# A change to a kernel

A Trainium2 kernel in Tile. Each change is traced through the code before it is run; then its result is given, and at the end why.

## The inputs

From the reference program:

~~~python
D_MODEL = 1024
BATCH = 1
SEQ = 1024
DEPTH = 1
ATTN_HEADS = 8
ATTN_KV_HEADS = 2
ATTN_HEAD_DIM = 64
ATTN_GROUP = ATTN_HEADS // ATTN_KV_HEADS
WINDOW = 128
ATTN_BLOCK = WINDOW
ATTN_Q_WIDTH = ATTN_HEADS * ATTN_HEAD_DIM
ATTN_KV_WIDTH = ATTN_KV_HEADS * ATTN_HEAD_DIM
MLSTM_HEADS = 4
MLSTM_QK_DIM = 64
MLSTM_V_DIM = 128
MLSTM_QK_WIDTH = MLSTM_HEADS * MLSTM_QK_DIM
MLSTM_V_WIDTH = MLSTM_HEADS * MLSTM_V_DIM
MLSTM_CHUNK = 128
CONV_WIDTH = 4
D_FF = -(-(8 * D_MODEL) // (3 * 256)) * 256
NORM_EPS = 1e-6
SPLIT_SIZES = (ATTN_Q_WIDTH, ATTN_KV_WIDTH, ATTN_KV_WIDTH,
               2 * MLSTM_QK_WIDTH, MLSTM_V_WIDTH,
               MLSTM_V_WIDTH, MLSTM_HEADS, MLSTM_HEADS,
               D_MODEL, D_MODEL)
IN_WIDTH = sum(SPLIT_SIZES)
kernel_name = "hybrid_swa_sink_alibi_mlstm_gated_swiglu"
_drawn_inputs = setup_inputs
def setup_inputs(seed: int = 0) -> dict:
    key = jax.random.key(seed)
    ks = jax.random.split(key, 20)
    f32 = jnp.float32
    def nrm(k, shape, scale):
        return jax.random.normal(k, shape, f32) * scale
    return {
        "x": nrm(ks[0], (BATCH, SEQ, D_MODEL), 1.0),
        "norm1_g": 1.0 + nrm(ks[1], (DEPTH, D_MODEL), 0.02),
        "w_in": nrm(ks[2], (DEPTH, D_MODEL, IN_WIDTH), D_MODEL ** -0.5),
        "conv_w": nrm(ks[3], (DEPTH, CONV_WIDTH, 2 * MLSTM_QK_WIDTH), CONV_WIDTH ** -0.5),
        "conv_b": nrm(ks[4], (DEPTH, 2 * MLSTM_QK_WIDTH), 0.01),
        "i_bias": nrm(ks[5], (DEPTH, MLSTM_HEADS), 0.1),
        "f_bias": jnp.linspace(3.0, 6.0, MLSTM_HEADS, dtype=f32)[None, :] + nrm(ks[6], (DEPTH, MLSTM_HEADS), 0.1),
        "mlstm_norm_g": 1.0 + nrm(ks[7], (DEPTH, MLSTM_V_WIDTH), 0.02),
        "attn_sinks": nrm(ks[8], (DEPTH, ATTN_HEADS), 0.5),
        "w_attn_branch": nrm(ks[9], (DEPTH, ATTN_Q_WIDTH, D_MODEL), ATTN_Q_WIDTH ** -0.5),
        "w_mlstm_branch": nrm(ks[10], (DEPTH, MLSTM_V_WIDTH, D_MODEL), MLSTM_V_WIDTH ** -0.5),
        "w_out": nrm(ks[11], (DEPTH, D_MODEL, D_MODEL), D_MODEL ** -0.5),
        "norm2_g": 1.0 + nrm(ks[12], (DEPTH, D_MODEL), 0.02),
        "w_ffn_gate": nrm(ks[13], (DEPTH, D_MODEL, D_FF), D_MODEL ** -0.5),
        "w_ffn_up": nrm(ks[14], (DEPTH, D_MODEL, D_FF), D_MODEL ** -0.5),
        "w_ffn_down": nrm(ks[15], (DEPTH, D_FF, D_MODEL), D_FF ** -0.5),
        "final_norm_g": 1.0 + nrm(ks[16], (D_MODEL,), 0.02),
    }
def setup_inputs(seed=0):
    import zlib
    import numpy as np
    out = dict(_drawn_inputs(seed))
    spreads = {}
    factors = {'norm1_g': 3.939,
     'conv_b': 30.729,
     'i_bias': 64.0,
     'mlstm_norm_g': 8.0,
     'attn_sinks': 32.361,
     'norm2_g': 4.062,
     'final_norm_g': 8.167}
    for name, (base, spread) in spreads.items():
        noise = np.random.default_rng([zlib.crc32(name.encode()), seed]).standard_normal(out[name].shape)
        drawn = base * np.exp(spread * noise) if base else spread * noise
        out[name] = __import__('jax').numpy.asarray(drawn.astype(out[name].dtype))
    for name, factor in factors.items():
        out[name] = (out[name] * factor).astype(out[name].dtype)
    return out
~~~

## The kernel

This version passes the check below. Parts that the changes do not touch are left out, as marked.

~~~python
from contextlib import ExitStack
import numpy as np
import concourse.bass as bass
import concourse.tile as tile
from concourse import mybir
from concourse._compat import with_exitstack
F32 = mybir.dt.float32
F32R = mybir.dt.float32r
AF = mybir.ActivationFunctionType
ALU = mybir.AluOpType
PSUM = bass.MemoryType.PSUM
P = 128
S = 1024
D = 1024
FF = 2816
KD = D // P
NF = FF // P
NT = S // P
HALF = 512
EPS = 1e-6
BIG = 3.0e38
BF16 = mybir.dt.bfloat16
C_G1, C_G2, C_G3, C_GM, C_CW, C_CB, C_SINK, C_IB, C_FB, C_SEL, C_HM, C_END = 0, 8, 16, 24, 28, 44, 48, 56, 57, 58, 66, 70
@with_exitstack
def hybrid_block(ctx, tc, xT, xt, par, g3row, cst, abias, w_fm, w_mv, w_br, w_pr, w_dn, out):
    nc = tc.nc
    V, A, G, T = nc.vector, nc.scalar, nc.gpsimd, nc.tensor
    NB, NX = 37, 1032
    cp = ctx.enter_context(tc.tile_pool(name="cp", bufs=1))
    sb = ctx.enter_context(tc.tile_pool(name="sb", bufs=1))
    wp = ctx.enter_context(tc.tile_pool(name="wp", bufs=1))
    wk = ctx.enter_context(tc.tile_pool(name="wk", bufs=3))
    sm = ctx.enter_context(tc.tile_pool(name="sm", bufs=2))
    dr = ctx.enter_context(tc.tile_pool(name="dr", bufs=1, space=bass.MemoryType.DRAM))
    pm = ctx.enter_context(tc.tile_pool(name="pm", bufs=3, space=PSUM))
    ph_a = ExitStack()
    pa = ph_a.enter_context(tc.tile_pool(name="pa", bufs=2, space=PSUM))
    ph_0 = ExitStack()
    p0 = ph_0.enter_context(tc.tile_pool(name="p0", bufs=6))
    def blk(name, dtype=F32, n=1024):
        return sb.tile([P, n], dtype, name=name, tag="blk", bufs=NB)
    def work(name, dtype=F32):
        return wk.tile([P, HALF], dtype, name=name, tag="wk", bufs=3)
    def mm_ps():
        return pm.tile([P, HALF], F32, name="mm", tag="mm", bufs=3)
    def sc_ps():
        return pa.tile([P, HALF], F32, name="sc", tag="sc", bufs=2)
    def tp_ps():
        return pa.tile([P, HALF], F32, name="tp", tag="tp", bufs=2)
    def po_ps():
        return pa.tile([P, HALF], F32, name="po", tag="po", bufs=1)
    lo_eng = [V]
    def split(hi, lo, src, eng=V):
        A.activation(hi, src, AF.Copy)
        eng.tensor_tensor(lo, src, hi.bitcast(F32), ALU.subtract)
    def weights(src, nk, w=P):
        return weights_split(weights_load(src, nk * w), nk, w)
    def weights_load(src, n):
        raw = wp.tile([P, n], F32, name="wraw", tag="wraw", bufs=2)
        nc.sync.dma_start(out=raw, in_=src)
        return raw
    def weights_split(raw, nk, w=P, parts_at=None):
# ... lines 63 to 65 left out
        def part(c):
            hi = wp.tile([P, per * w], F32R, name="whi", tag="whi", bufs=5)
            lo = wp.tile([P, per * w], F32R, name="wlo", tag="wlo", bufs=5)
            split(hi, lo, raw[:, c:c + per * w], lo_eng[0])
            parts.append((hi, lo))
        for c in range(0, n, per * w):
            part(c) if parts_at is None else parts_at.append(lambda c=c: part(c))
        def at(k):
            hi, lo = parts[k // per]
            o = (k % per) * w
            return hi[:, o:o + w], lo[:, o:o + w]
        return at
    def product(ps, terms, between=None):
        n = len(terms)
        for i, (ah, al, bh, bl) in enumerate(terms):
            T.matmul(ps, ah, bh, start=(i == 0), stop=False)
            T.matmul(ps, ah, bl, start=False, stop=False)
            T.matmul(ps, al, bh, start=False, stop=(i == n - 1))
            if i == 1 and between:
                between()
    def hs(h):
        return slice(h * HALF, (h + 1) * HALF)
    def proj(wt, act, nk, h, ps=None, between=None):
        ps = mm_ps() if ps is None else ps
        product(ps, [wt(k) + act(k, h) for k in range(nk)], between)
        return ps
    def pv2(b):
        return b.rearrange("p (h t) -> p h t", h=2)
    prm = cp.tile([P, C_END], F32, name="prm")
    nc.sync.dma_start(out=prm, in_=par)
    ones = cp.tile([P, P], F32, name="ones")
    V.memset(ones, 1.0)
    nhalf = cp.tile([P, 8], F32, name="nhalf")
    V.memset(nhalf, -0.5)
    idn = cp.tile([P, P], F32, name="idn")
    msk = cp.tile([P, P], F32, name="msk")
    selr = cp.tile([64, 8], F32R, name="selr")
    nsink = cp.tile([P, 8], F32, name="nsink")
    Rt = cp.tile([P, S], F32, name="Rt")
    rstd1 = cp.tile([P, NT], F32, name="rstd1")
    def rstd_of(dst, ss, n, nt):
        V.tensor_scalar(dst[:, :nt], ss, 1.0 / n, EPS, ALU.mult, ALU.add)
        G.tensor_tensor(dst[:, :nt], dst[:, :nt], nhalf[:, :nt], ALU.pow)
    def rows_of(dst, rs, c0, ps):
        for t in range(4):
            T.matmul(ps[:, t * P:(t + 1) * P], rs[:, c0 + t:c0 + t + 1].to_broadcast([P, P]), idn, start=True, stop=True)
        A.activation(dst, ps, AF.Copy)
    ones_r = cp.tile([P, P], F32R, name="ones_r")
    A.activation(ones_r, ones, AF.Copy)
    warm = po_ps()
    for _ in range(6):
        T.matmul(warm, ones_r, ones_r[:, 0:1].to_broadcast([P, HALF]), start=True, stop=True)
    u, wq = [], [None] * 4
    xrs = [p0.tile([P, S], F32, name="xr", tag="x", bufs=6) for k in range(4)]
    wr = [wp.tile([P, 1024], F32, name="wraw", tag="wraw", bufs=2) for i in range(2)]
    def load(dst, src, *halves):
        for h in halves or (None,):
            c = slice(0, 1024) if h is None else hs(h)
            nc.sync.dma_start(out=dst[:, c], in_=src[:, c])
# ... lines 125 to 136 left out
    for k in range(KD):
# ... lines 138 to 140 left out
        for h, c in enumerate((hs(0), hs(1)) if k < 2 else (slice(0, S),)):
            A.activation(h_[:, c], xr[:, c], AF.Copy, scale=g)
            V.scalar_tensor_tensor(l_[:, c], xr[:, c], g, h_[:, c].bitcast(F32), ALU.mult, ALU.subtract)
            if k == 0:
                todo[h][0]()
# ... lines 146 to 148 left out
        if k + 4 < KD:
            xr = p0.tile([P, S], F32, name="xr", tag="x", bufs=6)
# ... lines 151 to 156 left out
    ss1 = sm.tile([P, 8], F32, name="ss1", bufs=1)
    for t in range(NT):
        x_ = p0.tile([P, S], F32, name="xt", tag="x", bufs=6)
# ... lines 160 to 171 left out
    for i in range(4):
        wt = wq[i] or weights(w_fm[i], KD)
        for h in range(2):
            if i == 3 and h == 1:
                continue
            qps.append(proj(wt, u_, KD, h, banks[2 * i + h]()))
# ... lines 178 to 188 left out
    for h in range(2):
        ps = proj(wt, u_, KD, h)
        kf = work("kf")
        V.tensor_tensor(kf, ps, Rt[:, hs(h)], ALU.mult)
        for g in range(2):
            rows, rest = slice(g * 64, g * 64 + 64), slice(64 - g * 64, 128 - g * 64)
            kh, kl = khl[g][0][:, hs(h)], khl[g][1][:, hs(h)]
            A.activation(kh[rows], kf[rows], AF.Copy)
            A.activation(kh[rest], kf[rows], AF.Copy)
            V.tensor_tensor(kl[rows], kf[rows], kh[rows].bitcast(F32), ALU.subtract)
            V.tensor_copy(kl[rest], kl[rows].bitcast(F32))
    wt = weights(w_fm[5], KD)
    vT = blk("vT")
    vhl = []
    for h in range(2):
        ps = proj(wt, u_, KD, h)
        A.activation(vT[:, hs(h)], ps, AF.Copy)
    def v_tokens(h):
        pt = tp_ps()
# ... lines 208 to 211 left out
        for t in range(4):
            i = h * 4 + t
            A.activation(vf[:, t * P:(t + 1) * P], pt[:, t * P:(t + 1) * P], AF.Copy, scale=rstd1[:, i:i + 1])
        v_ = blk("vhl", F32R).rearrange("p (a b d) -> p a b d", a=8, b=2)
        vf = vf.rearrange("p (a d) -> p a d", a=8)
# ... lines 217 to 219 left out
    ab = sb.tile([P, 2048], BF16, name="ab", tag="blk", bufs=NB)
# ... lines 221 to 224 left out
    pA = ph_a1.enter_context(tc.tile_pool(name="pA", bufs=2))
    o = [[None, None], [None, None]]
    st_a = {}
    def attn_a(n, g):
# ... lines 229 to 232 left out
        sv = pA.tile([P, 4, 256], F32, name="s", bufs=2)
        mx = sm.tile([P, 4], F32, name="mx")
        qs = pA.tile([P, 4, P], F32R, name="qs", bufs=2)
        for p in range(2):
            src, d = pv2(qT[half][p])[rows, :, pos:pos + P], slice(2 * p, 2 * p + 2)
            A.activation(qs[rows, d], src, AF.Copy)
            G.tensor_tensor(qs[rest, d], src, qs[rows, d].bitcast(F32), ALU.subtract)
        for p in range(2):
            ps = sc_ps()
# ... lines 242 to 251 left out
        nm = sm.tile([P, 4], F32, name="nm")
        V.scalar_tensor_tensor(nm, mx, -1.0, nsink[:, sk], ALU.mult, ALU.min)
        es = sm.tile([P, 4], F32, name="es")
        V.tensor_tensor(es, nm, nsink[:, sk], ALU.subtract)
        den = sm.tile([P, 4], F32, name="den")
        for hh in range(4):
            A.activation(sv[:, hh, c0:256], sv[:, hh, c0:256], AF.Exp, bias=nm[:, hh:hh + 1], scale=1.0,
                         accum_out=den[:, hh:hh + 1])
        A.activation(es, es, AF.Exp)
# ... lines 261 to 265 left out
    def attn_b(n, g):
# ... lines 267 to 269 left out
        sv = st_a.pop((n, g))
        if g == 0 and n % 4 == 0:
            for p in range(2):
                o[half][p] = blk("o")
        pts = {}
        for kb in range(k0, 2):
# ... lines 276 to 278 left out
            hi = pA.tile([P, HALF], F32R, name="pth", bufs=3)
            lo = pA.tile([P, HALF], F32R, name="ptl", bufs=3)
# ... lines 281 to 283 left out
    def attn_c(n, g):
# ... lines 285 to 289 left out
        for kb in range(k0, 2):
            i = n - 1 + kb
            for e in range(2):
                T.matmul(po, vhl[i // 4][:, (i % 4) * 2 + g], pts[kb][e], start=(kb == k0 and e == 0), stop=(kb == 1 and e == 1))
        ot = pA.tile([64, HALF], F32, name="ot", bufs=1)
        A.activation(ot, po[64:128], AF.Copy)
        for p in range(2):
            V.tensor_tensor(pv2(o[half][p])[rows, :, pos:pos + P], pv2(po[0:64, p * 256:(p + 1) * 256]),
                            pv2(ot[:, p * 256:(p + 1) * 256]), ALU.add)
    qk = [[None, None], [None, None]]
    def conv_items():
        for i in range(4):
            wt = weights(w_fm[6 + i], KD)
            cr = blk("cr")
            for h in range(2):
# ... lines 305 to 312 left out
                for j in range(2, -1, -1):
                    lag = 3 - j
                    z0 = lag if h == 0 else 0
                    dst = acc if j else res
                    if j == 0 and z0:
                        V.tensor_copy(res[:, 0:z0], acc[:, 0:z0])
                    V.scalar_tensor_tensor(dst[:, z0:], cr[:, h * HALF + z0 - lag:(h + 1) * HALF - lag], cw(j),
                                           acc[:, z0:], ALU.mult, ALU.add)
                yield
    gt = cp.tile([P, 64], F32, name="gt")
    vbv = []
    def mv_items():
        for grp in range(2):
# ... lines 326 to 328 left out
            for t in range(NT):
                if grp == 0 and t % 2 == 0:
                    vbv.append(blk("vb", F32, NX).rearrange("p (c h v) -> p c h v", c=2, h=4))
                ps = mm_ps()
# ... lines 333 to 338 left out
                vd = vbv[t // 2][:, t % 2, grp * 2:grp * 2 + 2]
                A.activation(vd[:, :, 0:128], pv2(ps[:, 0:256]), AF.Copy, scale=rstd1[:, t:t + 1])
                V.tensor_scalar(vd[:, :, 128], ps[:, 0:2], 1.0, 1.0, ALU.max, ALU.min)
                V.tensor_scalar(gt[:, grp * 32 + t * 4:grp * 32 + t * 4 + 4], ps[:, 256:260], rstd1[:, t:t + 1], None, ALU.mult)
                yield
    def silu_qk():
        for i in range(4):
            for h in range(2):
                r = pv2(qk[i // 2][h])[:, i % 2]
                A.activation(r, r, AF.Silu, bias=prm[:, C_CB + i:C_CB + i + 1])
    def run(it, n=1):
        for _ in range(n):
            next(it, None)
    def gate(dst, wt, h, sigmoid=True):
        ps = proj(wt, u_, KD, h)
        V.tensor_tensor(dst, ps, Rt[:, hs(h)], ALU.mult)
        if sigmoid:
            A.activation(dst, dst, AF.Sigmoid)
    gad = dr.tile([KD, P, S], F32, name="gad")
    gmd = dr.tile([KD, P, S], F32, name="gmd")
    od = dr.tile([2, 2, P, S], F32, name="od")
    def ga_items():
        for j in range(KD):
            wt = weights(w_fm[10 + j], KD)
            ga = blk("ga")
            for h in range(2):
                gate(ga[:, hs(h)], wt, h, False)
                if h:
                    nc.sync.dma_start(out=gad[j], in_=ga)
                yield
# ... lines 369 to 385 left out
    nmub = cp.tile([64, HALF], F32R, name="nmub")
    nmu = cp.tile([32, P], F32, name="nmu")
    gtok = cp.tile([P, 160], F32, name="gtok")
    def gates():
# ... lines 390 to 398 left out
        A.activation(na, na, AF.Ln, bias=1.0)
        V.scalar_tensor_tensor(lf, f_, 0.0, na, ALU.min, ALU.subtract)
        yield
        gw = pA.tile([P, NX], F32, name="gw", tag="Y", bufs=2)[:, 0:1024].rearrange("p (a t) -> p a t", a=8)
        z, wi, enm, wst, mu, b_, cz = (gw[r32, a, :] for a in range(7))
        V.tensor_tensor_scan(b_, ones[r32, :], lf, 0.0, ALU.mult, ALU.add)
        V.tensor_tensor(z, ip, b_, ALU.subtract)
        V.tensor_tensor_scan(cz, z, z, -BIG, ALU.max, ALU.max)
        yield
# ... lines 408 to 410 left out
        row = sm.tile([1, 64], F32, name="row", bufs=1)
        V.tensor_copy(row, pc[0:1, 0:64])
        mpr = sm.tile([1, 36], F32, name="mpr", bufs=1)
# ... lines 414 to 421 left out
        mp = sm.tile([32, 1], F32, name="mp", bufs=1)
        V.tensor_copy(mp, pc2[r32, 0:1])
        V.tensor_scalar(mu, cz, mp, None, ALU.max)
        V.tensor_scalar(nmu, mu, -1.0, None, ALU.mult)
        A.activation(wi, mu, AF.Exp, bias=mp, scale=-1.0)
        V.tensor_tensor(na, b_, mu, ALU.add)
        A.activation(enm, na, AF.Exp, scale=-1.0)
        A.activation(wst, z, AF.Exp, bias=nmu[:, P - 1:P], scale=1.0)
        V.tensor_scalar(wst, wst, 0.125, None, ALU.mult)
        spread = work("spread")[r32].rearrange("p (h t) -> p h t", h=4)
        V.tensor_tensor(spread, nmu.unsqueeze(1).to_broadcast([32, 4, P]),
                        prm[r32, C_HM:C_HM + 4].unsqueeze(2).to_broadcast([32, 4, P]), ALU.mult)
        nv = nmub.rearrange("p (h t) -> p h t", h=4)
        A.activation(nv[0:32], spread, AF.Copy)
        V.tensor_tensor(nv[32:64], spread, nv[0:32].bitcast(F32), ALU.subtract)
        dg = sm.tile([32, 32], F32, name="dg", bufs=1)
        V.tensor_scalar(dg, idn[r32, r32], wi[:, P - 1:P], None, ALU.mult)
# ... lines 439 to 442 left out
        T.matmul(pt[:, 128:160], ones[r32, :], dg, start=True, stop=True)
        V.tensor_copy(gtok, pt[:, 0:160])
        yield
    tz, twi, tenm, tws, tdec = (gtok[:, a * 32:(a + 1) * 32] for a in range(5))
    hT = [None] * 4
    st_m, C = {}, [None]
    def hd(c, w, h):
        return pv2(qk[w][c // 4])[(h % 2) * 64:(h % 2) * 64 + 64, h // 2, (c % 4) * P:(c % 4 + 1) * P]
    def col(c, t_, h):
        return t_[:, c * 4 + h:c * 4 + h + 1]
    def slot(h):
        i = (h % 2) * 2 + h // 2
        return slice(i * P, (i + 1) * P)
    def ml_a(c):
        pw = mm_ps()
        T.matmul(pw, selr[:, c:c + 1].to_broadcast([64, P]), nmub, start=True, stop=True)
        x_ = pA.tile([P, NX], F32, name="wsw", tag="X", bufs=2)
# ... lines 460 to 462 left out
        for h in range(4):
            A.activation(w_[:, slot(h)], w_[:, slot(h)], AF.Exp, bias=col(c, tz, h), scale=1.0)
        for e in range(2):
            psc = sc_ps()
# ... lines 467 to 472 left out
        if c < NT - 1:
# ... lines 474 to 476 left out
            kw = pA.tile([P, 256], F32, name="kw", bufs=2)
# ... lines 478 to 480 left out
    def ml_b(c):
        sw, kw = st_m.pop(c)
        vc = vbv[c // 2][:, c % 2]
        y_ = pA.tile([P, NX], F32, name="num", tag="Y", bufs=2)
# ... lines 485 to 487 left out
        if c > 0:
            for e in range(2):
# ... lines 490 to 493 left out
                for i in range(2):
                    A.activation(num[:, 2 * i + e], pqv[:, i], AF.Copy, scale=col(c, twi, 2 * i + e))
        if c < NT - 1:
            Cn = pA.tile([P, 2, 129], F32, name="C", bufs=2)
# ... lines 498 to 518 left out
        den = sm.tile([P, 4], F32, name="mden")
# ... lines 520 to 522 left out
        ssq = sm.tile([P, 4], F32, name="mss")
        for h in range(4):
            A.activation(hn[:, h * P:(h + 1) * P], num[:, h, 0:128], AF.Square, scale=den[:, h:h + 1],
                         accum_out=ssq[:, h:h + 1])
        rstd_of(ssq, ssq, 128, 4)
# ... lines 528 to 531 left out
    def ml_c(c):
        hn = st_m.pop((c, 1))
        if c % 2 == 0:
            hT[c // 2] = blk("hT")
        ph = po_ps()
        for h in range(4):
            T.transpose(ph[:, h * P:(h + 1) * P], hn[:, h * P:(h + 1) * P], idn)
        A.activation(hT[c // 2].rearrange("p (h t) -> p h t", h=4)[:, :, (c % 2) * P:(c % 2 + 1) * P],
                     ph.rearrange("p (h t) -> p h t", h=4), AF.Copy)
    gates_ = gates()
    run(gates_)
# ... lines 543 to 548 left out
    pA = ph_a.enter_context(tc.tile_pool(name="pA2", bufs=2))
# ... lines 550 to 552 left out
    PG, PO, PF, PN = 0, 6, 10, 10 + 2 * NP2
    ORDER = (1, 6, 5, 7, 2, 3, 4)
    LA = 4
    def halves(t):
        return t if isinstance(t, list) else (t[:, 0:HALF], t[:, HALF:1024])
    def first_two(n0, *steps):
        return [(n, i) for i2 in steps for n in (n0, n0 + 1) for i in i2]
    SEQ = first_two(PG, (1,), (2,), (5,), (6, 7), (3, 4)) + [(n, i) for n in range(PG + 2, PO) for i in ORDER]
    NSG = len(SEQ)
# ... lines 562 to 565 left out
    def z_of(n):
        return fz["u" if n < PO else "m" if n < PF else "f"]
    def operand_sum(i, kt, R):
        (z11, z12), (z21, z22) = halves(R[2 * kt]), halves(R[2 * kt + 1])
        if i <= 3:
            return {1: z11, 2: z21, 3: z22}[i]
        dst, a, b, op = {5: (z11, z11, z12, ALU.subtract), 6: (z11, z22, z11, ALU.add),
                         7: (z12, z12, z22, ALU.subtract), 4: (z21, z21, z11, ALU.subtract)}[i]
        (V if kt % 2 else G).tensor_tensor(dst, a, b, op)
        return dst
    def operand_split(w, i, kt, src):
        z = blk("z" + w, F32R)
        split(z[:, 0:HALF], z[:, HALF:1024], src)
        fz[w][i, kt] = halves(z)
    def operand(w, i, kt, R):
        operand_split(w, i, kt, operand_sum(i, kt, R))
# ... lines 582 to 584 left out
    U_ = {}
    def u_load(kt, late=False):
        for k in (2 * kt, 2 * kt + 1):
            scale = prm[:, C_G1 + k:C_G1 + k + 1]
            if late:
                U_[k] = [work("xz"), work("xz") if k == 2 * kt else half("xz", "hs", 3)]
                for h in range(2):
                    nc.sync.dma_start(out=U_[k][h], in_=xT[k, :, hs(h)])
                    A.activation(U_[k][h], U_[k][h], AF.Copy, scale=scale)
            else:
                U_[k] = blk("xz")
                nc.sync.dma_start(out=U_[k], in_=xT[k])
                G.tensor_scalar(U_[k], U_[k], scale, 1.0, ALU.mult, ALU.mult)
    ml_a(0)
    run(gai)
    pieces, at_ = [], {}
    def u_piece(kt, done_, next_):
        if done_:
            operand_split("u", done_, kt, at_[done_, kt])
        if next_:
            at_[next_, kt] = operand_sum(next_, kt, U_)
# ... lines 606 to 623 left out
    pb = ctx.enter_context(tc.tile_pool(name="pb", bufs=1, space=PSUM))
    pC = ctx.enter_context(tc.tile_pool(name="pC", bufs=1))
    def half(name, tag, bufs):
        return pC.tile([P, HALF], F32, name=name, tag=tag, bufs=bufs)
    def ev_(name):
        return half(name, "ev", 7)
    n_mm = [0]
    def mm_ps():
        n_mm[0] += 1
        return bank(n_mm[0] % 2, 0)
    def st_ps():
        return pb.tile([P, HALF], F32, name="st", tag="st", bufs=2)
    def bank(s, i):
        if i == 3:
            return st_ps()
        if s == 0:
            return pm.tile([P, HALF], F32, name="mm", tag="mm", bufs=3)
        return pb.tile([P, HALF], F32, name="mb", tag="mb", bufs=3)
    raws, hl, sums = {}, {}, {}
    def load_pair(n):
        if n in raws or n >= PN:
            return
        r = [wp.tile([P, 1024], F32, name="wraw", tag="wraw", bufs=2)]
        odd = n < PO and n % 2
        r.append([half("wr2", "hs", 3), half("wr2", "hs", 3)] if odd else blk("wr2"))
        for i in range(2):
            if odd and i:
                for k in range(2):
                    nc.sync.dma_start(out=r[i][k], in_=w_pr[n, i, :, hs(k)])
# ... lines 653 to 655 left out
    def prep(g):
        n, i = SEQ[g]
        if (n, i) in ((PO, 4), (PO + 1, 4)):
            load_pair(n + 2)
        elif i == 6 and n + 1 not in (PG + 1, PF + 1) and not PO <= n + 1 <= PF:
            load_pair(n + 1)
        x11, x12, x21, x22 = raws[n]
        def s_(k, a, b):
            sums[n, k] = half("s_", "ws", 4)
            G.tensor_tensor(sums[n, k], a, b, ALU.add)
        if i in (5, 6) and (n, 5) not in sums:
            s_(5, x21, x22)
        if i == 6:
            s_(6, sums[n, 5], x11)
        elif i == 7:
            s_(7, x11, x21)
        elif i == 3:
            s_(3, x12, sums[n, 6])
        src = {1: x11, 2: x12, 4: x22}
        hi = wp.tile([P, HALF], F32R, name="whi", tag="whi", bufs=5)
        lo = wp.tile([P, HALF], F32R, name="wlo", tag="wlo", bufs=5)
        split(hi, lo, src[i] if i in src else sums[n, i])
        hl[n, i] = (hi, lo)
    def three(ps, xh, xl, zh, zl, start, stop, more):
        T.matmul(ps, xh, zh, start=start, stop=False, skip_group_check=more)
        T.matmul(ps, xh, zl, start=False, stop=False, skip_group_check=more)
        T.matmul(ps, xl, zh, start=False, stop=stop, skip_group_check=more)
    def seven(ps, n, i, more=False):
        hi, lo = hl.pop((n, i))
        z = z_of(n)
        for kt in range(4):
            c = slice(kt * P, (kt + 1) * P)
            zh, zl = z[i, kt]
            three(ps, hi[:, c], lo[:, c], zh, zl, kt == 0 and not more, kt == 3, more)
    bks, evs = {}, {}
    def product7(n, i, dst, out):
        s = n % 2
        b, e = bks.setdefault(n, {}), evs.setdefault(n, {})
        k = {1: 0, 2: 0, 6: 1, 7: 2, 4: 2, 5: 3, 3: 3}[i]
        more = i in (2, 3, 4)
        if not more:
            b[k] = bank(s, k)
        seven(b[k], n, i, more)
        if i == 1:
            e["v"] = ev_("v")
            A.activation(e["v"], b[0], AF.Copy)
        elif i == 6:
            V.tensor_tensor(e["v"], b[1], e["v"], ALU.subtract)
        elif i == 5:
            e["d5"] = ev_("d5")
            A.activation(e["d5"], b[3], AF.Copy)
        elif i == 7:
            e["w"] = ev_("w")
            V.tensor_tensor(e["w"], b[2], e["v"], ALU.add)
            G.tensor_tensor(e["w"], e["w"], e["d5"], ALU.subtract)
            out(n, 3, e["w"])
        elif i == 2:
            out(n, 0, b[0])
        else:
            ij = 1 if i == 3 else 2
            c = dst(n, ij)
            V.tensor_tensor(c, b[k], e["v"], ALU.subtract if i == 3 else ALU.add)
            out(n, ij, c)
    late = []
    def out_gate(n, ij, c):
        j, h = 2 * n + ij // 2, ij % 2
        dst = c if ij else ev_("c")
        (V if ij in (0, 1) else G).tensor_tensor(dst, c, Rt[:, hs(h)], ALU.mult)
        late.append(lambda: sig_gate(dst, j, h))
    def sig_gate(dst, j, h):
        A.activation(dst, dst, AF.Sigmoid)
        if j >= 4:
            late.append(lambda: nc.sync.dma_start(out=gmd[j - 4, :, hs(h)], in_=dst))
            return
        for q in range(2):
            t = hT[h * 2 + q][:, j * 256:(j + 1) * 256]
            V.scalar_tensor_tensor(t, t, prm[:, C_GM + j:C_GM + j + 1], dst[:, q * 256:(q + 1) * 256], ALU.mult, ALU.mult)
    load_pair(PG)
    u_load(2, True)
    load_pair(PG + 1)
    prep(0)
    prep(1)
    todo_u = [lambda i=i, kt=kt: operand("u", i, kt, U_) for kt in (2, 3) for i in (5, 6, 7, 4)]
    for t in todo_u[:4]:
        t()
    prep(2)
    prep(3)
    u_load(3, True)
    todo_u = todo_u[4:]
    os_, hs_, mg, gmv, wt_y = {}, {}, {}, {}, {}
    def load_o(h, p):
        os_[h, p] = blk("o")
        nc.sync.dma_start(out=os_[h, p], in_=od[h, p])
    def split_o(h, p):
        hi, lo = blk("oh", F32R), blk("ol", F32R)
        split(hi, lo, os_[h, p])
        os_[h, p] = (pv2(hi), pv2(lo))
    def load_g(j):
        for d, src, nm in ((mg, gad, "mg"), (gmv, gmd, "gv")):
            d[j] = blk(nm)
            nc.sync.dma_start(out=d[j], in_=src[j])
    for g in range(NSG):
        n, i = SEQ[g]
        if g + LA < NSG:
            prep(g + LA)
        if g in (0, 1, 3, 8):
            todo_u.pop(0)()
        now = late[:]
        product7(n, i, lambda n, ij: ev_("c"), out_gate)
        for f_ in now:
            late.remove(f_)
            f_()
        if n == PO - 1:
            if i == 1:
                for h in range(2):
                    for p in range(2):
                        load_o(h, p)
                load_g(0)
            elif i in (5, 7, 2, 3):
                k = (5, 7, 2, 3).index(i)
                split_o(k // 2, k % 2)
                if i == 2:
                    wt_y[0] = weights(w_br[0], 4)
    while late:
        late.pop(0)()
    for h in range(2):
        for p in range(2):
            hi, lo = (pv2(blk("hh", F32R)), pv2(blk("hl", F32R)))
            hs_[h, p] = hi, lo
            for q in range(2):
                c = slice(q * 256, (q + 1) * 256)
                split(hi[:, :, c], lo[:, :, c], pv2(hT[h * 2 + q][:, p * HALF:(p + 1) * HALF]))
    o_ = lambda k, h: tuple(b[:, k % 2] for b in os_[h, k // 2])
    h_ = lambda k, h: tuple(b[:, k % 2] for b in hs_[h, k // 2])
    for j in range(KD):
        if j + 1 < KD:
            load_g(j + 1)
        wt = wt_y.get(j) or weights(w_br[j], 4)
        wy = weights(w_br[8 + j], 4)
        if j == KD - 1:
            load_pair(PO)
            load_pair(PO + 1)
            prep(NSG)
            prep(NSG + 1)
        A.activation(mg[j], mg[j], AF.Sigmoid)
        if j % 2:
            for i in (1, 5):
                operand("m", i, j // 2, mg)
        for h in range(2):
            ps = proj(wt, o_, 4, h)
            V.tensor_tensor(mg[j][:, hs(h)], ps, mg[j][:, hs(h)], ALU.mult)
        for h in range(2):
            ps = proj(wy, h_, 4, h)
            V.tensor_tensor(gmv[j][:, hs(h)], ps, gmv[j][:, hs(h)], ALU.mult)
            G.tensor_tensor(mg[j][:, hs(h)], gmv[j][:, hs(h)], mg[j][:, hs(h)], ALU.add)
    x2d = dr.tile([NT, P, D], F32, name="x2d")
    hd_ = dr.tile([7, NP2, P, HALF], F32, name="hd_")
    ss2 = cp.tile([P, NT, KD], F32, name="ss2")
    rstd2 = cp.tile([P, 8], F32, name="rstd2")
    F_, xres, later = {}, {}, []
    def to_tokens(xc, j, h):
        pt = bank(j // 2 % 2, 0)
        for t in range(4):
            T.transpose(pt[:, t * P:(t + 1) * P], xc[:, t * P:(t + 1) * P], idn)
        x_, junk = work("x2"), gtok[:, 0:P]
        for q in range(2):
            c = slice(q * 256, (q + 1) * 256)
            if q == 0:
                A.activation(x_[:, c], pt[:, c], AF.Copy)
            else:
                V.tensor_copy(x_[:, c], pt[:, c])
        for t in range(4):
            c = slice(t * P, (t + 1) * P)
            A.activation(junk, x_[:, c], AF.Square, accum_out=ss2[:, h * 4 + t, j:j + 1])
        nc.sync.dma_start(out=x2d[h * 4:(h + 1) * 4, :, j * P:(j + 1) * P].rearrange("t p c -> p t c"),
                          in_=x_.rearrange("p (t c) -> p t c", t=4))
    def load_res(n, ij):
        j, h = 2 * (n - PO) + ij // 2, ij % 2
        xres[n, ij] = half("xr", "hs", 3)
        nc.sync.dma_start(out=xres[n, ij], in_=xT[j, :, hs(h)])
    def out_x(n, ij, c):
        j, h = 2 * (n - PO) + ij // 2, ij % 2
        xc = c if ij else ev_("xc")
        (V if ij == 0 else G).tensor_tensor(xc, c, xres.pop((n, ij)), ALU.add)
        if j not in F_:
            F_[j] = blk("f")
        A.activation(F_[j][:, hs(h)], xc, AF.Copy, scale=prm[:, C_G2 + j:C_G2 + j + 1])
        later.append((xc, j, h))
        if len(later) > 2:
            to_tokens(*later.pop(0))
    sgs = {}
    def h_store(p, i, src):
        if i:
            nc.sync.dma_start(out=hd_[i - 1, p], in_=src)
    def h_sums(p, h):
        x11, x21, x12, x22 = (h[k] for k in range(4))
        def s_(i, a, b, op, eng):
            t = half("hs", "hs", 3)
            eng.tensor_tensor(t, a, b, op)
            h_store(p, i, t)
            return t
        s_(7, x11, x21, ALU.subtract, G)
        s1 = s_(5, x21, x22, ALU.subtract, G)
        s2 = s_(6, s1, x11, ALU.subtract, G)
        s_(3, x12, s2, ALU.add, V)
    def dst_h(n, ij):
        return sgs[n][ij] if n % 2 == 0 else ev_("c")
    def out_h(n, ij, c):
        dst = sgs[n][ij]
        if n % 2 == 0:
            (G if ij == 3 else V).tensor_tensor(dst, c, Rt[:, hs(ij % 2)], ALU.mult)
            A.activation(dst, dst, AF.Silu)
        else:
            (V if ij in (0, 2) else G).tensor_tensor(dst, c, dst, ALU.mult)
            h_store((n - PF) // 2, {0: 1, 1: None, 2: 2, 3: 4}[ij], dst)
            if ij == 2:
                h_sums((n - PF) // 2, sgs[n])
    DORD = (1, 5, 2, 3, 6, 7, 4)
    NC_ = 7 * NP2
    LD, LP = 6, 4
    draw, dop, sT, dtm = {}, {}, {}, {}
    def t_at(p):
        if (p // 2) not in sT:
            sT[p // 2] = blk("sT")
        return halves(sT[p // 2])[p % 2]
    def dload(c):
        i, p = DORD[c // NP2], c % NP2
        t = blk("ld")
        draw[c] = t
        nc.sync.dma_start(out=t[:, 0:HALF], in_=hd_[i - 1, p])
        def ld(k, j, dst=None):
            dst = ev_("lz") if dst is None else dst
            nc.sync.dma_start(out=dst, in_=w_dn[2 * p + k, :, hs(j)])
            return dst
        z = t[:, HALF:1024]
        if i in (1, 2, 3):
            ld(*{1: (0, 0), 2: (1, 0), 3: (1, 1)}[i], z)
        elif i == 5:
            dtm[c] = ld(0, 0), ld(0, 1)
        elif i == 7:
            dtm[c] = ld(1, 1), ld(0, 1)
        elif i == 6:
            dtm[c] = (ld(1, 1),)
        else:
            dtm[c] = (ld(1, 0),)
    def dprep(c):
        i, p = DORD[c // NP2], c % NP2
        t = draw.pop(c)
        z, tm = t[:, HALF:1024], dtm.pop(c, None)
        if i == 5:
            G.tensor_tensor(t_at(p), *tm, ALU.add)
            A.activation(z, t_at(p), AF.Copy)
        elif i == 6:
            G.tensor_tensor(t_at(p), tm[0], t_at(p), ALU.add)
            A.activation(z, t_at(p), AF.Copy)
        elif i == 7:
            G.tensor_tensor(z, *tm, ALU.add)
        elif i == 4:
            G.tensor_tensor(z, tm[0], t_at(p), ALU.add)
        hi, lo = blk("xzh", F32R), blk("xzl", F32R)
        split(hi, lo, t)
        dop[c] = hi, lo
    todo = [("m", i, kt, mg) for i in (6, 7, 2, 3, 4) for kt in range(4)]
    early_f = {(PO + 2, 5): [(1, 0)], (PO + 3, 1): [(1, 1)], (PO + 3, 5): [(5, 0)], (PO + 2, 6): [(5, 1)],
               (PO + 2, 7): [(6, 0)], (PO + 3, 6): [(6, 1)], (PO + 3, 7): [(7, 0), (7, 1)], (PO + 2, 2): [(1, 2)],
               (PO + 2, 3): [(5, 2)], (PO + 2, 4): [(6, 2)], (PO + 3, 2): [(1, 3)],
               (PO + 3, 3): [(5, 3)], (PO + 3, 4): [(6, 3)]}
    need = [(n + k, ij) for n in (PO, PO + 2) for k, ijs in ((0, (3,)), (1, (3,)), (0, (0, 1, 2)), (1, (0, 1, 2))) for ij in ijs]
    for _ in range(3):
        load_res(*need.pop(0))
    prep(NSG + 2)
    prep(NSG + 3)
    for g in range(NSG, len(SEQ)):
        n, i = SEQ[g]
        if g + LA < len(SEQ):
            prep(g + LA)
        if n < PF:
            if (n, i) in ((PF - 1, 7), (PF - 1, 2)):
                load_pair(PF + (i == 2))
            product7(n, i, lambda n, ij: ev_("c"), out_x)
            if i in (7, 2, 3, 4) and need:
                load_res(*need.pop(0))
            for i_, kt in early_f.get((n, i), ()):
                operand("f", i_, kt, F_)
            if (n, i) == (PF - 1, 4):
                todo = [("f", 7, kt, F_) for kt in (2, 3)] + [("f", i_, kt, F_) for i_ in (2, 3, 4) for kt in range(4)]
        else:
            if i == 1 and n % 2 == 0:
                sgs[n] = sgs[n + 1] = [x for _ in range(2) for x in halves(blk("sg"))]
            if (n, i) == (PF, 7):
                held = []
                product7(n, i, dst_h, lambda *a: held.append(a))
            elif (n, i) == (PF + 1, 6):
                product7(n, i, dst_h, out_h)
                for h in range(2):
                    rows_of(Rt[:, hs(h)], rstd2, h * 4, pm.tile([P, HALF], F32, name="mm", tag="mm", bufs=3))
                out_h(*held[0])
            else:
                product7(n, i, dst_h, out_h)
            if later:
                to_tokens(*later.pop(0))
                if not later:
                    V.tensor_reduce(rstd2, ss2, mybir.AxisListType.X, ALU.add)
                    rstd_of(rstd2, rstd2, D, NT)
        if n == PN - 1 and i in (7, 2, 3):
            for c in {7: range(LP), 2: range(2), 3: range(2, LP)}[i]:
                (dload if i == 7 else dprep)(c)
        for _ in range(2):
            if todo:
                operand(*todo.pop(0))
    def dmm(ps, c, t, start, stop, more):
        (xh, zh), (xl, zl) = (halves(x) for x in dop[c])
        ts = slice(t * P, (t + 1) * P)
        three(ps, xh[:, ts], xl[:, ts], zh, zl, start, stop, more)
    def quarters(name):
        return [x for _ in range(2) for x in halves(blk(name))]
    for c in range(LP, LD):
        dload(c)
    g3 = blk("g3")
    nc.sync.dma_start(out=g3, in_=g3row)
    b1, b2 = None, None
    e, xo, ss3 = {}, {}, {}
    def load_x2(t):
        xo[t] = blk("xo")
        nc.sync.dma_start(out=xo[t], in_=x2d[t])
    def add_r(t, d, src):
        V.scalar_tensor_tensor(xo[t][:, hs(d)], src, rstd2[:, t:t + 1], xo[t][:, hs(d)], ALU.mult, ALU.add)
    def add_scaled(t, d, c):
        A.activation(c, c, AF.Copy, scale=rstd2[:, t:t + 1])
        G.tensor_tensor(xo[t][:, hs(d)], c, xo[t][:, hs(d)], ALU.add)
    def square(t, d):
        if t not in ss3:
            ss3[t] = sm.tile([P, 4], F32, name="ss3", bufs=4)
        A.activation(work("junk"), xo[t][:, hs(d)], AF.Square, scale=D ** -0.5, accum_out=ss3[t][:, d:d + 1])
    def finish(t):
        ss = ss3[t]
        rs = ss[:, 3:4]
        V.tensor_scalar(rs, ss[:, 0:1], ss[:, 1:2], EPS, ALU.add, ALU.add)
        G.tensor_tensor(rs, rs, nhalf[:, 0:1], ALU.pow)
        for d in range(2):
            x_ = xo[t][:, hs(d)]
            V.scalar_tensor_tensor(x_, x_, rs, g3[:, hs(d)], ALU.mult, ALU.mult)
            nc.sync.dma_start(out=out[0, t * P:(t + 1) * P, hs(d)], in_=x_)
    def evacuated(i, t, ps):
        if t == 0 and i in (1, 5, 3):
            e[i] = quarters("e")
        if i in (1, 5, 3):
            A.activation(e[i][t], ps, AF.Copy)
        elif i == 2:
            add_r(t, 0, ps)
            square(t, 0)
        elif i == 6:
            v, c12 = e[1][t], e[3][t]
            V.tensor_tensor(v, ps, v, ALU.add)
            V.tensor_tensor(c12, c12, v, ALU.subtract)
            add_scaled(t, 1, c12)
            square(t, 1)
            if t > 0:
                finish(t - 1)
        elif i == 7:
            w, c22 = e[1][t], e[5][t]
            V.tensor_tensor(w, ps, w, ALU.add)
            V.tensor_tensor(c22, c22, w, ALU.subtract)
            add_r(t + 4, 0, w)
            add_scaled(t + 4, 1, c22)
            square(t + 4, 1)
        else:
            add_r(t + 4, 0, ps)
            square(t + 4, 0)
            finish(t + 4)
    for q, i in enumerate(DORD):
        more = i in (2, 3)
        if i in (1, 6, 4):
            b1 = [bank(0, t) for t in range(4)]
        elif i in (5, 7):
            b2 = [bank(1, t) for t in range(4)]
        bs = b1 if i in (1, 2, 6, 4) else b2
        if i in (2, 7):
            if i == 7:
                finish(3)
            for t in range(4):
                load_x2(t if i == 2 else t + 4)
        tail = LP if i == 4 else 0
        for p in range(NP2):
            c = q * NP2 + p
            if c + LD < NC_:
                dload(c + LD)
            if c + LP < NC_:
                dprep(c + LP)
            if p < NP2 - tail:
                for t in range(4):
                    dmm(bs[t], c, t, p == 0 and not more, p == NP2 - 1, more)
        for t in range(4):
            for p in range(NP2 - tail, NP2):
                dmm(bs[t], q * NP2 + p, t, False, p == NP2 - 1, more)
            evacuated(i, t, bs[t])
def _layout(i):
    f = np.float32
    a = {k: np.asarray(v) for k, v in i.items()}
    x = a["x"][0]
    xT = np.ascontiguousarray(x.T).reshape(KD, P, S)
    par = np.zeros((P, C_END), f)
    par[:, C_G1:C_G1 + 8] = a["norm1_g"][0].reshape(8, P).T
    par[:, C_G2:C_G2 + 8] = a["norm2_g"][0].reshape(8, P).T
    par[:, C_G3:C_G3 + 8] = a["final_norm_g"].reshape(8, P).T
    par[:, C_GM:C_GM + 4] = a["mlstm_norm_g"][0].reshape(4, P).T
    par[:, C_CW:C_CW + 16] = a["conv_w"][0].reshape(4, 4, P).transpose(2, 1, 0).reshape(P, 16)
    par[:, C_CB:C_CB + 4] = a["conv_b"][0].reshape(4, P).T
    par[:, C_SINK:C_SINK + 8] = a["attn_sinks"][0][None, :]
    par[0:32, C_IB] = np.tile(a["i_bias"][0], 8)
    par[0:32, C_FB] = np.tile(a["f_bias"][0], 8)
    r = np.arange(64) % 32
    par[0:64, C_SEL:C_SEL + 8] = r[:, None] // 4 == np.arange(8)[None, :]
    par[0:64, C_HM:C_HM + 4] = r[:, None] % 4 == np.array([0, 2, 1, 3])[None, :]
    causal = np.arange(P)[:, None] <= np.arange(P)[None, :]
    cst = np.concatenate([np.eye(P, dtype=f), np.where(causal, 0.0, -1.0e30).astype(f)], axis=1)
    dist = (np.arange(P)[:, None] - np.arange(2 * P)[None, :] + P)
    valid = (dist >= 0) & (dist < P)
    slopes = np.exp2(-8.0 * np.arange(1, 9, dtype=f) / 8).astype(f)
    ab = np.stack([np.where(valid, -(sl * dist.astype(f)), -BIG).astype(f) for sl in slopes])
    import ml_dtypes
    abias = np.ascontiguousarray(ab.transpose(1, 0, 2)).reshape(P, 2048).astype(ml_dtypes.bfloat16)
    def cols(w):
        K, N = w.shape
        return np.ascontiguousarray(w.reshape(K // P, P, N // P, P).transpose(2, 1, 0, 3)).reshape(N // P, P, K)
    w = a["w_in"][0]
    aq = w[:, 0:512].reshape(D, 2, 4, 64).transpose(0, 2, 1, 3).reshape(D, 512)
    w_fm = cols(np.concatenate([aq, w[:, 512:1280], w[:, 2312:3336]], axis=1))
    mv = w[:, 1280:1792]
    g0 = np.concatenate([mv[:, 0:256], w[:, 2304:2308]], axis=1)
    g1 = np.concatenate([mv[:, 256:512], w[:, 2308:2312]], axis=1)
    w_mv = np.stack([g.reshape(2, 4, P, 260).transpose(0, 2, 1, 3).reshape(2, P, 1040) for g in (g0, g1)])
    wa = a["w_attn_branch"][0].reshape(2, 4, 64, D).transpose(1, 0, 2, 3).reshape(512, D)
    w_br = np.concatenate([cols(wa), cols(a["w_mlstm_branch"][0])], axis=0)
    pairs = lambda t: cols(t).reshape(t.shape[1] // 256, 2, P, 4, 2, P).transpose(0, 1, 2, 4, 3, 5).reshape(-1, 2, P, D)
    gu = np.stack([pairs(a[k][0]) for k in ("w_ffn_gate", "w_ffn_up")], axis=1).reshape(-1, 2, P, D)
    w_pr = np.concatenate([pairs(np.concatenate([w[:, 1792:2304], w[:, 3336:4360]], axis=1)), pairs(a["w_out"][0]), gu])
    w_dn = a["w_ffn_down"][0].reshape(NF, P, D)
    return [xT, x.reshape(NT, P, D), par, np.tile(a["final_norm_g"][None, :], (P, 1)), cst, abias, w_fm, w_mv, w_br, w_pr, w_dn]
_NAMES = ["xT", "xt", "par", "g3row", "cst", "abias", "w_fm", "w_mv", "w_br", "w_pr", "w_dn"]
def kernel(**inputs):
    import concourse.bacc as _bacc
    from concourse.bass_utils import run_bass_kernel_spmd as _run
    nc = _bacc.Bacc("TRN2", target_bir_lowering=False, num_devices=1, dynamic_dma_scratch_size=1024)
    arrays, args = {}, []
    for name, arr in zip(_NAMES, _layout(inputs)):
        arr = np.ascontiguousarray(arr)
        arrays[f"in_{name}_dram"] = arr
        args.append(nc.dram_tensor(f"in_{name}_dram", arr.shape, mybir.dt.from_np(arr.dtype), kind="ExternalInput").ap())
    args.append(nc.dram_tensor("out_0_dram", (1, S, D), F32, kind="ExternalOutput").ap())
    with tile.TileContext(nc) as tc:
        hybrid_block(tc, *args)
    r = _run(nc, [arrays], core_ids=[0])
    return r.results[0]["out_0_dram"]
~~~

## The check

Each version is built for the chip and then run in the instruction-level simulator with its race detector on. The run must end, and the outputs must be finite and agree with the reference within bounds. A version can fail by a data race, a semaphore race, a deadlock, NaN or inf, wrong values, a read of memory that it has not written, or a refusal by the build. The simulator fills memory that was never written with NaN and refuses most reads of bytes that still belong to an earlier tile. Tile gives a tile its slot at its first write; tiles of one tag take their slots in the order in which the code first writes them, while other ready work may be reordered; a deadlock over slots is found when the kernel is built.

## Change 1, to the kernel above

~~~diff
--- before.py
+++ after.py
@@ -870,7 +870,7 @@
             h_store((n - PF) // 2, {0: 1, 1: None, 2: 2, 3: 4}[ij], dst)
             if ij == 2:
                 h_sums((n - PF) // 2, sgs[n])
-    DORD = (1, 5, 2, 3, 6, 7, 4)
+    DORD = (1, 5, 3, 6, 7, 4, 2)
     NC_ = 7 * NP2
     LD, LP = 6, 4
     draw, dop, sT, dtm = {}, {}, {}, {}
@@ -895,8 +895,6 @@
         elif i == 7:
             dtm[c] = ld(1, 1), ld(0, 1)
         elif i == 6:
-            dtm[c] = (ld(1, 1),)
-        else:
             dtm[c] = (ld(1, 0),)
     def dprep(c):
         i, p = DORD[c // NP2], c % NP2
@@ -904,14 +902,12 @@
         z, tm = t[:, HALF:1024], dtm.pop(c, None)
         if i == 5:
             G.tensor_tensor(t_at(p), *tm, ALU.add)
-            A.activation(z, t_at(p), AF.Copy)
-        elif i == 6:
-            G.tensor_tensor(t_at(p), tm[0], t_at(p), ALU.add)
-            A.activation(z, t_at(p), AF.Copy)
         elif i == 7:
             G.tensor_tensor(z, *tm, ALU.add)
-        elif i == 4:
-            G.tensor_tensor(z, tm[0], t_at(p), ALU.add)
+        if i in (5, 6, 4):
+            A.activation(z, t_at(p), AF.Copy)
+        if i in (3, 6):
+            G.tensor_tensor(t_at(p), z if i == 3 else tm[0], t_at(p), ALU.add)
         hi, lo = blk("xzh", F32R), blk("xzl", F32R)
         split(hi, lo, t)
         dop[c] = hi, lo
@@ -980,9 +976,6 @@
         nc.sync.dma_start(out=xo[t], in_=x2d[t])
     def add_r(t, d, src):
         V.scalar_tensor_tensor(xo[t][:, hs(d)], src, rstd2[:, t:t + 1], xo[t][:, hs(d)], ALU.mult, ALU.add)
-    def add_scaled(t, d, c):
-        A.activation(c, c, AF.Copy, scale=rstd2[:, t:t + 1])
-        G.tensor_tensor(xo[t][:, hs(d)], c, xo[t][:, hs(d)], ALU.add)
     def square(t, d):
         if t not in ss3:
             ss3[t] = sm.tile([P, 4], F32, name="ss3", bufs=4)
@@ -997,45 +990,41 @@
             V.scalar_tensor_tensor(x_, x_, rs, g3[:, hs(d)], ALU.mult, ALU.mult)
             nc.sync.dma_start(out=out[0, t * P:(t + 1) * P, hs(d)], in_=x_)
     def evacuated(i, t, ps):
-        if t == 0 and i in (1, 5, 3):
+        if t == 0 and i in (1, 5, 3, 6):
             e[i] = quarters("e")
         if i in (1, 5, 3):
             A.activation(e[i][t], ps, AF.Copy)
-        elif i == 2:
+            if i == 3:
+                add_r(t, 0, e[1][t])
+        elif i == 6:
+            v, c12 = e[6][t], e[3][t]
+            V.tensor_tensor(v, ps, e[1][t], ALU.add)
+            V.tensor_tensor(c12, c12, v, ALU.subtract)
+            add_r(t, 1, c12)
+            square(t, 1)
+        elif i == 7:
+            w, c22 = e[6][t], e[5][t]
+            V.tensor_tensor(w, ps, w, ALU.add)
+            V.tensor_tensor(c22, c22, w, ALU.subtract)
+            add_r(t + 4, 1, c22)
+            add_r(t + 4, 0, w)
+            square(t + 4, 1)
+        else:
+            t = t + 4 if i == 4 else t
             add_r(t, 0, ps)
             square(t, 0)
-        elif i == 6:
-            v, c12 = e[1][t], e[3][t]
-            V.tensor_tensor(v, ps, v, ALU.add)
-            V.tensor_tensor(c12, c12, v, ALU.subtract)
-            add_scaled(t, 1, c12)
-            square(t, 1)
-            if t > 0:
-                finish(t - 1)
-        elif i == 7:
-            w, c22 = e[1][t], e[5][t]
-            V.tensor_tensor(w, ps, w, ALU.add)
-            V.tensor_tensor(c22, c22, w, ALU.subtract)
-            add_r(t + 4, 0, w)
-            add_scaled(t + 4, 1, c22)
-            square(t + 4, 1)
-        else:
-            add_r(t + 4, 0, ps)
-            square(t + 4, 0)
-            finish(t + 4)
+            finish(t)
     for q, i in enumerate(DORD):
-        more = i in (2, 3)
+        more = i == 3
         if i in (1, 6, 4):
             b1 = [bank(0, t) for t in range(4)]
-        elif i in (5, 7):
+        elif i != 3:
             b2 = [bank(1, t) for t in range(4)]
-        bs = b1 if i in (1, 2, 6, 4) else b2
-        if i in (2, 7):
-            if i == 7:
-                finish(3)
+        bs = b1 if i in (1, 6, 4) else b2
+        if i in (3, 7):
             for t in range(4):
-                load_x2(t if i == 2 else t + 4)
-        tail = LP if i == 4 else 0
+                load_x2(t if i == 3 else t + 4)
+        tail = LP if i == 2 else 0
         for p in range(NP2):
             c = q * NP2 + p
             if c + LD < NC_:
~~~

### Trace

1. Hunks in order.
   - `DORD` becomes `(1, 5, 3, 6, 7, 4, 2)`, which reorders the seven down-projection products.
   - `dload`: `i == 6` loads `ld(1, 0)` into `dtm`, and `i == 4` loads nothing into `dtm` (tag `ev`).
   - `dprep`: `t_at(p)` (the `sT` tiles, tag `blk`) is now updated at 3 and 6 and copied to `z` at 5, 6 and 4.
   - `add_scaled` is removed.
   - `evacuated`: a fourth `quarters("e")` at 6, P1 added to `xo` at 3, and `finish(t)` for both row halves moved to the last branch. It touches `e`, `xo`, `ss3` and `junk`.
   - Main loop: `more` only for 3, new bank choice, `load_x2` at 3 and 7, and `tail` moves to product 2.

2. Are the right-hand operands still right? Write w11, w12, w21, w22 for rows 2p, 2p+1 and column halves 0, 1.
   - At 5, `t_at = w11 + w12` and `z` copies it.
   - At 3, `ld(1, 1)` puts w22 in `z`, then `t_at` becomes w11 + w12 + w22.
   - At 6, `z` copies that sum, then `t_at` gains `tm[0] = ld(1, 0) = w21`.
   - At 7, `z = w22 + w12`.
   - At 4, `z` copies w11 + w12 + w22 + w21.
   
   The old code gave the same `z` for each `i`. `dprep` runs in ascending `c`, so for p = 0, 5 and 10 the update at 3 comes after the one at 5. Tile orders the GpSimd write after the ScalarE copy of the same `sT` bytes. All these operands are in SBUF, so GpSimd may read them. For `i == 4`, `tm` is None and no branch reads it. The operands agree.

3. Do the output sums agree?
   - Product 3 accumulates onto 5 in `b2`: `more` is true, so `start` is False at p = 0. `e[5]` is read out before product 3, and `e[3] = P5 + P3`.
   - `v = P6 + P1` goes into `e[6][t]`, and `c12 = e[3] - v`.
   - At 7, `w = P7 + v` in `e[6]`, and `c22 = P5 - w`.
   - Rows `t + 4`, half 0 get `w` and then P4.
   - Rows `t`, half 0 get `e[1] = P1` at 3 and P2 at the end.
   
   The old code formed P1 + P2 in the bank; the new code forms it in `xo`. `xo[t]` is loaded by `load_x2(t)` at `i == 3`, ahead of `add_r(t, 0, e[1][t])`. Each VectorE `add_r` has at most one PSUM tensor input, as the Trainium skill requires. The algebra holds.

4. Are the PSUM banks in order? `b1` is allocated at 1, 6, 4 (tag `mm` for t = 0..2, `st` for t = 3). `b2` is allocated at 5, 7, 2 (tag `mb` for t = 0..2, `st` for t = 3). The two `st` slots alternate: 1, 5, 6, 7, 4, 2. The slot of 1 is read out before 6, that of 5/3 before 7, 6 before 4, and 7 before 2. Three `mm` and three `mb` slots suffice. Nothing is open twice in one bank.

5. Does `blk` (37 slots) still hold everything in code order?
   - Product 6: `sT` 6, `dop` about 10, `ld` about 3, `g3` 1, `e` 8 and `xo` 4, about 32.
   - Product 7: `e[1]` and `e[3]` are finished, so `e` is 4 while `xo` is 8, about 32 again.
   
   There are slots to spare in both, and the `ev` tag now carries fewer tiles.

6. `finish` has moved, so who holds `ss3`? The line is `ss3[t] = sm.tile([P, 4], F32, name="ss3", bufs=4)`, which the diff leaves as it was: four slots for eight row blocks. The first write is in `square`, through `accum_out=ss3[t][:, d:d + 1]`. The last accesses are in `finish(t)`, through `rs = ss[:, 3:4]` and the two scaling instructions that read `rs`.
   - Before: `ss3[0..3]` were first written at product 2; `finish(0..2)` ran in product 6 and `finish(3)` at the head of product 7, before `square(4, 1)`. All four slots were free again.
   - After, product 6: `square(0, 1)` to `square(3, 1)` take slots 0 to 3.
   - After, product 7, t = 0: `square(t + 4, 1)` makes `ss3[4]`, a fifth tile. `finish(0..3)` stands only in the `else` branch with `i == 2`, which is q = 6, two products later.
   
   So `ss3[4]` needs a slot that only `finish(0)` to `finish(3)` can release.

7. Could the scheduler run product 2 ahead and so release a slot? Product 2's matmuls do not need `ss3[4]`. Product 7's banks are freed by VectorE reads that also do not need it, so parts of product 2 might proceed. But `finish(0)` reads `ss[:, 0:1]`, which is written only by `square(0, 0)` in product 2. That instruction also writes `work("junk")`, tag `wk`.
   
   `square(4, 1)` writes a `junk` tile of the same tag too, earlier in the code. First writes of one tag go in code order, so the `junk` of `square(0, 0)` must follow that of `square(4, 1)`. The latter is the very instruction that waits for an `ss3` slot.
   
   The ring is: `square(4, 1)` waits for a slot of `ss3[0..3]`; each is released only after its `finish`; `finish(0)` waits for `square(0, 0)`, and the others likewise for `square(1..3, 0)`; each of those waits behind `square(4, 1)` in tag `wk`. Reordering does not open it.

8. Could the tag be wider than it looks? No other printed tile is named `ss3`, and the call itself asks for `bufs=4`. Another tile in the tag would only add holders. Slots held by 0..3 number exactly four, so no free one is left.

9. Remaining places. `tail` at 2 leaves the last four `c` for the per-`t` loop. By p = 6 of q = 6 the last `dprep` has been issued, so these operands exist. At most about ten `dop` tiles are held, as in step 5. The left-out lines (inside `load_pair`, `attn_*` and the rest) come earlier and do not bear on this ring.

10. Weighing: operands, sums, banks and `blk` slots close. The `ss3` ring of steps 6 and 7 does not depend on timing, and it is met while the build schedules, before any value is computed. The forecast is a deadlock over the four `ss3` slots, found when the kernel is built.

Verdict before the run: it deadlocks (chance of passing: 3 in 100).

### Result

The version deadlocked.

~~~text
DeadlockException: Deadlock detected!
Tile ss3_11016 (needed by I-11018, InstActivation from kernel.py::982) is waiting for a slot of tag 'ss3' (without tag= or offset=, a tile's tag is its name) of pool 'sm' (bufs=4); all of that tag's slots are held by ss3_10750, ss3_10756, ss3_10762, ss3_10768.
If the tiles on a line above must be live at the same time, raise bufs= for their tag or give some of them another tag.
  line 1095, in kernel: with tile.TileContext(nc) as tc:
~~~

## Trying a fix

Steps 6 and 7 found this. ss3_11016 is `ss3[4]`, wanted by the `AF.Square` of `square(4, 1)`; ss3_10750, ss3_10756, ss3_10762 and ss3_10768 are `ss3[0]` to `ss3[3]`. All eight row blocks need their own four columns at once, and one [P, 32] tile supplies them.

~~~diff
--- before.py
+++ after.py
@@ -972,4 +972,5 @@
     b1, b2 = None, None
     e, xo, ss3 = {}, {}, {}
+    ss3_all = sm.tile([P, 32], F32, name="ss3", bufs=1)
     def load_x2(t):
         xo[t] = blk("xo")
@@ -979,5 +980,5 @@
     def square(t, d):
         if t not in ss3:
-            ss3[t] = sm.tile([P, 4], F32, name="ss3", bufs=4)
+            ss3[t] = ss3_all[:, t * 4:(t + 1) * 4]
         A.activation(work("junk"), xo[t][:, hs(d)], AF.Square, scale=D ** -0.5, accum_out=ss3[t][:, d:d + 1])
     def finish(t):
~~~

One tile in one slot leaves nothing for `square(4, 1)` to wait for, and each row block keeps its columns until its `finish`. The tile takes 128 bytes per partition, as four padded 32-byte slots did, so SBUF use should not grow. The `blk` count peaks near 32 of 37, and `ev` near 6 of 7. The main risk is a second fault that the deadlock hid in the reordered products; the sums and banks, recounted, show none. Chance of passing: 88 in 100.

The patched version passed the check.

The run confirms that the one `ss3` tile fits and that the reordered products pass; the patched version was not run on a chip. It cures the fault, keeps the whole change and requests no further slots. The peaks for `blk` and `ev` stay counts from the code. The cause says that row blocks "need their own four columns"; the printed lines use three, 0, 1 and 3. No other place needs mending.

## Why change 1 failed

The case turns on the slot rule in the check's description: a tile takes its slot at its first write, so a fifth live tile of a tag with `bufs=4` needs an earlier release. Before the change, `finish(t - 1)` in product 6 and `finish(3)` at the head of product 7 gave all four slots back before `square(4, 1)`, and so the same allocation line passed.

On a chip. The build stops while the instructions are being ordered, so no program exists and nothing reaches a chip.

The trace in hindsight. The forecast was right. Step 6 decided it, and its count holds.

Step 1 is false in "`finish(t)` for both row halves moved to the last branch": only the calls for rows 0 to 3 moved there. `finish(t + 4)` already stood in that branch.

Step 7's link through `wk` follows from the code and the stated first-write rule, but the message names only `ss3`, so that link is not shown by the run.

The `blk` total of 32 recounts: 6 + 10 + 3 + 1 + 8 + 4, then 6 + 10 + 3 + 1 + 4 + 8. The patched version keeps the new product order and bank choice, so the doubts in steps 2 to 5 and 9 are settled for the check.

To carry over. When a reordering moves the last reader of a tagged tile later, count how many tiles of that tag are then live at once in code order, leaving out those already released, and compare that with `bufs`, even where the allocation line is untouched. If the count is larger, ask whether the readers that would release a slot can run without the write that waits for it; where they cannot, the build deadlocks.
